# A change to a kernel

A Trainium2 kernel in raw Bass. Each change is traced through the code before it is run; then its result is given, and at the end why.

## The inputs

From the reference program:

~~~python
D_MODEL = 1024
BATCH = 1
SEQ = 512
DEPTH = 1
MEM_LEN = 256
HEAD_DIM = 64
ATTN_WIDTH = D_MODEL // 2
N_Q_HEADS = ATTN_WIDTH // HEAD_DIM
N_KV_HEADS = N_Q_HEADS // 4
Q_PER_KV = N_Q_HEADS // N_KV_HEADS
WINDOW = 128
BLOCK = 128
CONV_CH = D_MODEL // 4
CONV_WIDTH = 31
MEM_WIDTH = D_MODEL // 4
N_MEM_HEADS = MEM_WIDTH // HEAD_DIM
MIX_WIDTH = ATTN_WIDTH + CONV_CH + MEM_WIDTH
ROPE_THETA = 500000.0
ROPE_DIM = HEAD_DIM // 4
D_FF = 256 * math.ceil(8 * D_MODEL / 3 / 256)
EPS = 1e-6
Q_COLS = N_Q_HEADS * HEAD_DIM
KV_COLS = N_KV_HEADS * HEAD_DIM
GLU_COLS = 2 * CONV_CH
MQ_COLS = N_MEM_HEADS * HEAD_DIM
IN_COLS = Q_COLS + 2 * KV_COLS + GLU_COLS + MQ_COLS
SPLITS = [Q_COLS, Q_COLS + KV_COLS, Q_COLS + 2 * KV_COLS, Q_COLS + 2 * KV_COLS + GLU_COLS]
DEPTH_2 = 2
N_MIXERS = 2
N_HEADS = 16
N_KV_HEADS_2 = 4
GROUP = N_HEADS // N_KV_HEADS_2
IDX_HEADS = 8
IDX_DIM = 64
TOPK_MAX = 256
Q_BLOCK = 128
ROPE_THETA_2 = 10000.0
CONV_WIDTH_2 = 3
NORM_EPS = 1e-6
def setup_inputs(seed=0):
    out = dict(first_inputs(seed))
    for name, value in second_inputs(seed + 1).items():
        if name != "x":
            out[name + "_2"] = value
    return out
def setup_inputs(seed=0):
    import zlib
    import numpy as np
    out = dict(_drawn_inputs(seed))
    spreads = {}
    factors = {'g_q': 7.972,
     'g_k': 7.877,
     'sinks': 64.0,
     'b_dw': 3.859,
     'g_conv_ln': 2.918,
     'b_conv_ln': 8.0,
     'g_mem': 8.0,
     'g_mq': 8.0,
     'g_mk': 8.0,
     'norm1_g_2': 4.602,
     'norm2_g_2': 7.299,
     'attn_q_norm_g_2': 8.0,
     'attn_k_norm_g_2': 8.0,
     'idx_k_ln_g_2': 8.0,
     'idx_k_ln_b_2': 8.0}
    for name, (base, spread) in spreads.items():
        noise = np.random.default_rng([zlib.crc32(name.encode()), seed]).standard_normal(out[name].shape)
        drawn = base * np.exp(spread * noise) if base else spread * noise
        out[name] = __import__('jax').numpy.asarray(drawn.astype(out[name].dtype))
    for name, factor in factors.items():
        out[name] = (out[name] * factor).astype(out[name].dtype)
    return out
~~~

## The kernel

This version passes the check below. Parts that the changes do not touch are left out, as marked.

~~~python
from contextlib import ExitStack
import math
import numpy as np
import concourse.bass as bass
from concourse import mybir
ALU = mybir.AluOpType
ACT = mybir.ActivationFunctionType
F32 = mybir.dt.float32
F32R = mybir.dt.float32r
BF16 = mybir.dt.bfloat16
I32 = mybir.dt.int32
AX_X = mybir.AxisListType.X
P = 128
T = 512
D = 1024
KC = D // P
FF = 2816
FC = FF // P
M = 256
TT = T // P
MT = M // P
# ... lines 22 to 32 left out
CONV_A = 31
# ... lines 34 to 65 left out
    def at(self, key):
        assert self.keys[self.given] == key, (key, self.keys[self.given])
        self.given += 1
        return self.sem
def build(nc, A, out):
    ctx = ExitStack()
    with ctx:
# ... lines 73 to 91 left out
        (matsA, _, qnA, ropA, memx, mh_hi, mh_lo, qA, kA, vA, mq, mk, mv, _, glu, conv, sig, pA, pTA, hsA, hrA,
         ident16A, mask16A, qscA, qnsA, osbA) = stage_memory([
            ("matsA", NMATS, F32), ("roomA", 2 * P, F32), ("qnA", 2 * T, F32), ("ropA", 2 * T, F32), ("memx", KC * M, F32), ("mh_hi", KC * M, F32R), ("mh_lo", KC * M, F32R),
            ("qA", 4 * T, F32), ("kA", T, F32), ("vA", TT * 2 * HV, F32), ("mq", 2 * T, F32), ("mk", 2 * M, F32),
            ("mv", 2 * MT * 2 * HV, F32), ("roomA2", 2 * T, F32), ("glu", 2 * (PAD_A + T), F32),
            ("conv", 2 * T, F32), ("sig", T, F32), ("pA", 4 * M, F32),
            ("pTA", 4 * M, F32), ("hsA", 2 * T, F32), ("hrA", T, F32),
            ("ident16A", P, BF16), ("mask16A", 2 * P, BF16), ("qscA", 64, F32), ("qnsA", 64, F32), ("osbA", 4 * P, F32)])
        _, outA_lo, outA_hi = stage_memory([("under_outA", 4 * P, F32), ("outA_lo", KC * T, F32R), ("outA_hi", KC * T, F32R)])
        (matsB, _, qB, kB, vB, qi, ki, _, dmask, score, relu, pB, pTB, qnB, hsB, hrB, ropB, kraw,
         ident16B, mask16B, qscB, qnsB, osbB) = \
            stage_memory([
                ("matsB", NMATS, F32), ("roomB", 2 * P, F32), ("qB", 8 * T, F32), ("kB", 2 * T, F32), ("vB", TT * 4 * HV, F32),
                ("qi", 4 * T, F32), ("ki", T, F32), ("roomB2", 2 * T, F32), ("dmask", 9 * P, BF16),
                ("score", 9 * P, F32), ("relu", 2 * T, F32), ("pB", 4 * T, F32),
                ("pTB", 4 * T, F32), ("qnB", 2 * T, F32), ("hsB", 2 * T, F32), ("hrB", T, F32), ("ropB", 2 * T, F32),
# ... lines 108 to 134 left out
        def chunk(t, k, width=T):
            return t[:, k * width:(k + 1) * width]
# ... lines 137 to 144 left out
        PAIRS_A = [("win", j, b) for j in range(4) for b in range(TT)] + [("mem", j, b) for j in range(2) for b in range(TT)]
        PAIRS_B = [("dsa", j, b) for b in range(TT) for j in range(8)]
        TILES_A = ["g0", "a0", "kA", "g1", "a1", "vA", "qA0", "qA1", "qA2", "qA3", "mq0", "mq1",
                   "mk0", "mk1", "mv0", "mv1"]
        TILES_B = ["ki", "wi", "qi0", "qi1", "qi2", "qi3", "vB0", "vB1", "kB0", "kB1"] + [f"qB{t}" for t in range(8)]
        first_job, at = {}, 0
        for stage, count in (("ffn0", UP_JOBS + DOWN_JOBS), ("mixA", len(TILES_A)), ("outA", KC),
                             ("ffn1", UP_JOBS + DOWN_JOBS), ("mixB", len(TILES_B)), ("outB", KC),
# ... lines 153 to 187 left out
        h_lo_done = sem("h_lo_done")
# ... lines 189 to 217 left out
        def has_norm(t):
            return t[:2] in ("kA", "qA", "mq", "mk", "kB", "qB", "ki")
        def has_rope(t):
            return t[:2] in ("kA", "qA", "kB", "qB", "ki", "qi")
        def is_token_major(t):
            return t[:2] in ("vA", "mv", "vB", "wi")
        def is_query(t):
            return t[:2] in ("qA", "mq", "qB")
        HEADS = [t for t in TILES_A + TILES_B if has_norm(t) or has_rope(t)]
        NORMS = [t for t in HEADS if has_norm(t) and not is_query(t)]
        SQUARES = [t for t in HEADS if has_norm(t)]
        SCALED = [t for t in HEADS if is_query(t) or t[:2] == "qi"]
        def step_of_rope(t):
            if t == "ki":
                return 6
            at = (TILES_A if t in TILES_A else TILES_B).index(t)
# ... lines 234 to 237 left out
        ROPES = [t for tiles in (TILES_A, TILES_B) for m in range(len(tiles) + 4) for t in ropes_at(tiles, m)]
# ... lines 239 to 241 left out
        h_scaled = Marks(sem("h_scaled"), SCALED)
# ... lines 243 to 249 left out
        h_sin = Marks(sem("h_sin"), ROPES)
# ... lines 251 to 254 left out
        def before_in_ring(t):
            mine, n = ring_of(t)
            return mine[n - 2] if n >= 2 else None
        def straight(t):
            if t in RINGED:
                return chunk(qnA if t in TILES_A else qnB, ring_of(t)[1] % 2)
            return {"kA": pA[:, 0:T], "ki": kraw[:, :], "kB0": chunk(pB, 2), "kB1": chunk(pB, 3)}[t]
        def turned(t):
            if t in RINGED:
                return chunk(pTA if t in TILES_A else pTB, ring_of(t)[1] % 2)
            return {"kA": pA[:, T:2 * T], "ki": chunk(pTB, 2), "kB0": chunk(pTB, 2), "kB1": chunk(pTB, 3)}[t]
        def rot_sem(t):
            if t in RINGED:
                n = ring_of(t)[1]
                return rot_ring[n % 2 + (0 if t in TILES_A else 2)], 64 * (n // 2 + 1)
            return rot_key[t], 64
        def norm_columns(t, which):
            n = [u for u in NORMS if (u in TILES_A) == (t in TILES_A)].index(t)
            hr, count = (hrA if t in TILES_A else hrB), (2 * MT if t[:2] == "mk" else 2 * TT)
            return hr[:, which * 64 + n * 8:which * 64 + n * 8 + count]
        evac = Marks(sem("evac"), [t for t in TILES_A + TILES_B if is_token_major(t) or t == "ki" or t[0] == "g"])
        TURNED = [t for t in TILES_A + TILES_B if is_token_major(t)]
        v_turned = Marks(sem("v_turned"), TURNED)
        v_done = Marks(sem("v_done"), TURNED)
        def tile_bank(t):
            if t in TILES_B:
                return bank(TILES_B.index(t) % 4)
            m = TILES_A.index(t)
            return bank({0: 0, 1: 1, 2: 3, 3: 5}.get(m, (m + 1) % 2))
        def turn_bank(t):
            return bank(6) if t in TILES_A else tile_bank(t)
        def features_of(t):
            if t == "vA":
                return sig[:, :]
            if t[:2] == "mv":
                return sig[:, int(t[2]) * M:(int(t[2]) + 1) * M]
            return relu[0:8, 0:T] if t == "wi" else chunk(pB, int(t[2]))
        glu_done = Marks(sem("glu_done"), ["a0", "a1"])
        QUERIES = [t for t in TILES_A if is_query(t)], [t for t in TILES_B if is_query(t)]
        PAIRS = PAIRS_A + PAIRS_B
        HALVES = [pair + (half,) for pair in PAIRS for half in range(2)]
        GROUPS = [("a", n) for n in range(len(PAIRS_A) // 2)] + [("b", n) for n in range(len(PAIRS_B) // 2)]
        def keys_of(pair):
            return {"win": P if pair[2] == 0 else 2 * P, "mem": M, "dsa": (pair[2] + 1) * P}[pair[0]]
# ... lines 299 to 326 left out
        u_pt_act = Marks(sem("u_pt_act"), [p for p in PAIRS if not kept_by_dve(p)])
# ... lines 328 to 332 left out
        o_out = Marks(sem("o_out"), GROUPS)
# ... lines 334 to 336 left out
        G_ORDER = GROUPS[:len(PAIRS_A) // 2] + ["c0", "c1"] + GROUPS[len(PAIRS_A) // 2:]
        g_hi = Marks(sem("g_hi"), G_ORDER)
        g_lo = Marks(sem("g_lo"), G_ORDER)
        IDX = [(b, h) for b in range(1, TT) for h in range(8)]
        i_score = Marks(sem("i_score"), IDX)
        i_relu = Marks(sem("i_relu"), IDX)
        i_sum = Marks(sem("i_sum"), IDX)
        TOPS = []
        for b in range(1, TT):
# ... lines 346 to 354 stand in the diff
        def index_step(m):
            return index_slot(m, 0) + index_slot(m, 1)
        starts = {1: 0, 2: 2 * P, 3: 5 * P}
        TAB = ["ang", "turns", "whole", "r1p", "r1", "r2p", "r2", "r3p", "r3", "clamp"]
        d_conv = Marks(sem("d_conv"), [(t, c) for c in range(2) for t in range(CONV_A)])
        d_misc = Marks(sem("d_misc"),
                       ["g0_scaled", "a0_scaled", "onesA", "ident16A", "mask16A", "mem_rstd"] +
# ... lines 362 to 364 left out
        a_misc = Marks(sem("a_misc"),
                       ["sink8", ("tabA", "sin"), ("tabA", "abs"), ("tabA", "cos"), "mem_std", "mem_hi", "stdA",
                        "conv_sq0", "conv_sq1", "conv_std", "conv_y0", "conv_y1",
                        ("tabB", "sin"), ("tabB", "abs"), ("tabB", "cos"), "stdB"])
# ... lines 369 to 382 left out
        def after(eng, marks, key):
            eng.wait_ge(marks.sem, marks.value[key])
# ... lines 385 to 389 left out
        def _(sp):
            def load(first, i, step, src):
                slot, width = first % RING, src.shape[-1]
                sp.wait_ge(w_lo_done, i * step + (first + 1))
                sp.dma_start(w_raw[:, slot * WT:slot * WT + width], src).then_inc(w_in[slot], 16)
            def tile_of(w, n):
                return A[w][bass.ds(n, 1), :, :].rearrange("a p n -> (a p) n")
            def up_tile(n, i, s):
                load(first_job[f"ffn{n}"] + s, i, 4, tile_of(f"{('gate', 'up')[s % 2]}{n}", i * 2 + s // 2))
            def ffn(n):
# ... lines 400 to 403 left out
                with sp.Fori(1, FC // 2) as i:
                    for s in range(4):
                        up_tile(n, i, s)
                with sp.Fori(0, KC) as j:
                    for s in range(4):
                        load(J + UP_JOBS + s, j, 4,
                             A[f"down{n}"][bass.ds(j, 1), :, DOWN_CUTS[s] * P:DOWN_CUTS[s + 1] * P]
                             .rearrange("a p n -> (a p) n"))
            def project(stage, count):
                J = first_job[stage]
                with sp.Fori(0, count // 4) as i:
                    for s in range(4):
                        load(J + s, i, 4, tile_of(WEIGHTS[stage], i * 4 + s))
            sp.dma_start(cols[:, :], A["cols"]).then_inc(consts_in, 16)
            for k in range(KC):
                if k < 2:
                    up_tile(0, 0, k)
                sp.dma_start(chunk(x, k), A["x"][k]).then_inc(x_in[k], 16)
# ... lines 422 to 424 left out
            sp.dma_start(identity[:, :], A["mats"][:, 0:P]).then_inc(identity_in, 16)
            def swap_halves(t):
                if t in TILES_A:
                    sp.wait_ge(swaps_cleared, 1)
                if t in RINGED:
                    after(sp, h_scaled, t)
                    if before_in_ring(t):
                        after(sp, h_sin, before_in_ring(t))
                else:
                    after(sp, h_normed, t)
                    if t == "kB0":
                        after(sp, h_sin, "ki")
                half = 8 if t in TILES_A else HD // 2
                for head in range(0, P, HD):
                    for to, of in ((head, head + half), (head + half, head)):
                        sp.dma_start(turned(t)[to:to + half, :], straight(t)[of:of + half, :]).then_inc(rot_sem(t)[0], 16)
            def mixer(tiles, mix, last, weights):
                J = first_job[mix]
                for j in range(len(tiles) + KC):
                    if j < len(tiles):
                        width = KC * 8 if tiles[j] == "wi" else WT
                        if tiles is TILES_B and j in (4, 5):
                            after(sp, shift_acc, (3, j - 4, KC - 1))
                        load(J + j, 0, 4, A[weights][j, :, 0:width])
                    else:
                        load(J + j, 0, 4, A[WEIGHTS[last]][j - len(tiles)])
# ... lines 451 to 456 left out
            mixer(TILES_B, "mixB", "outB", "w_mix_b")
# ... lines 458 to 461 left out
            for j in range(KC):
                sp.wait_ge(x_done, 8 * 7 + j + 1)
                sp.dma_start(out[j], chunk(x, j)).then_inc(out_done, 16)
            sp.wait_ge(out_done, 16 * KC)
        @block.gpsimd
        def _(pool):
            def ada_load(n, piece):
                pool.wait_ge(ada_sum_done, n * 8 + (2 * piece + 2))
                src = A["ada_w"][bass.ds(n, 1), :, piece * 2 * ADA:(piece + 1) * 2 * ADA]
# ... lines 471 to 486 left out
            def tables(which, positions, freq, turn):
                pool.wait_ge(ada_sum_done, 8 * ADA_PER_FFN * turn + 4)
                if turn == 2:
                    after(pool, h_roped, "qA3")
                pool.dma_start(tab_one.bitcast(I32), A[positions]).then_inc(pos_in, 16)
                pool.wait_ge(pos_in, 16 * turn)
                def did(step):
                    return g_misc.at((which, step))
                def stands(step):
                    after(pool, g_misc, (which, step))
# ... lines 497 to 503 left out
                for part, step, before in ((PI_A, "r1", "whole"), (PI_B, "r2", "r1"), (PI_C, "r3", "r2")):
                    stands(before)
                    pool.tensor_scalar(tab_sin, tab_two, part, None, ALU.mult).then_inc(did(step + "p"), 1)
                    stands(step + "p")
                    pool.tensor_tensor(tab_one, tab_one, tab_sin, ALU.subtract).then_inc(did(step), 1)
# ... lines 509 to 516 left out
            pool.memset(pA[:, T:2 * T], 0.0).then_inc(swaps_cleared, 1)
            pool.dma_start(memx[:, :], A["mem"]).then_inc(stage_in, 16)
            pool.dma_start(matsA[:, :], A["mats"]).then_inc(stage_in, 16)
            def halve_memory(part, done, before):
                after(pool, g_misc, before)
                pool.tensor_tensor(qA[:, 0:part * M], qA[:, 0:part * M], qA[:, part * M:2 * part * M], ALU.add)\
# ... lines 523 to 534 stand in the diff
                    after(pool, a_misc, "mem_hi")
                    for k in range(4):
                        low = pool.tensor_tensor(chunk(mh_lo, k), chunk(memx, k), f32(chunk(mh_hi, k)), ALU.subtract)
                    low.then_inc(mem_low, 1)
            after(pool, h_roped, "qA3")
# ... lines 540 to 544 left out
            pool.dma_start(matsB[:, :], A["mats"]).then_inc(stage_in, 16)
            for j in range(LEAD, len(TILES_B) + KC):
                split(first_job["mixB"] + j)
            after(pool, h_roped, "qB7")
            ada_steps(2)
        @block.tensor
        def _(pe):
            def product(ready, dest, pairs, first, last):
                for n, ((s_hi, s_lo), (m_hi, m_lo)) in enumerate(pairs):
# ... lines 554 to 557 left out
                    mm = pe.matmul(dest, s_lo, m_hi, start=False, stop=last and n == len(pairs) - 1)
# ... lines 559 to 562 left out
            def take(first, i=0, step=4):
                pe.wait_ge(w_lo_done, i * step + (first + 1 + RING))
# ... lines 565 to 585 left out
            def first_two(js, n, pairs=1):
# ... lines 587 to 594 left out
                for pair in range(pairs):
                    last = pair == pairs - 1
                    take(js + 2 * pair + 1)
                    for k in range(KC):
# ... lines 599 to 607 left out
                        if (pair, k) == TOTAL_AT.get(n):
                            norm_total(n)
                        if (pair, k) == SPREAD_AT.get(n):
                            norm_spread(n)
            def ffn(n):
                J = first_job[f"ffn{n}"]
                N = 2 * n
                def up(i, modulation, first=False, normed_first=None):
                    if first:
                        first_two(J, N, RAW_PAIRS.get(N, 1))
                    if normed_first == 0:
                        pe.wait_ge(hid_done, i * 2 + (n * FC + 1))
                        take(J + 1, i)
                        for k in range(KC):
                            pe.wait_ge(h_lo_done, N * KC + k + 1)
# ... lines 623 to 626 left out
                    for s in range(2 * RAW_PAIRS.get(N, 1) if first else 2 if normed_first == 0 else 0, 4):
# ... lines 628 to 630 left out
                        ready = (lambda k: pe.wait_ge(h_lo_done, N * KC + k + 1)) if s == normed_first else None
# ... lines 632 to 641 left out
                def down(i):
                    for s in range(8):
                        tile, part = s // 4, s % 4
                        js = J + UP_JOBS + s
                        pe.wait_ge(hid_lo_done, n * FC + DOWN_CUTS[part + 1] + 2)
                        if part == 0:
                            pe.wait_ge(x_done, i * 2 + (8 * (2 * n + 1) + tile - 1))
                        take(js, i, 8)
                        c0, c1 = DOWN_CUTS[part], DOWN_CUTS[part + 1]
                        product(None, bank(4 + tile),
                                [(weights(js, c - c0), (chunk(hid_hi, c), chunk(hid_lo, c))) for c in range(c0, c1)],
                                part == 0, part == 3).then_inc(job_done, 1)
# ... lines 654 to 688 left out
            def freed(tiles, m):
                if m < 4:
                    return
                t = tiles[m - 4] if tiles is TILES_B else tiles[{4: 1, 5: 0}.get(m, m - 2)]
                if is_token_major(t):
                    after(pe, v_done if tiles is TILES_B else evac, t)
# ... lines 695 to 698 left out
                elif is_query(t) or t[:2] == "qi":
                    after(pe, h_scaled, t)
                else:
                    after(pe, h_gained, t)
            def tile_job(tiles, stage, m, n_norm, between):
# ... lines 704 to 706 left out
                ready = (lambda k: pe.wait_ge(h_lo_done, n_norm * KC + k + 1)) if m == 2 else None
# ... lines 708 to 711 left out
                for k in range(KC):
                    if ready:
                        ready(k)
                    if mem:
                        mm = product(None, dest[:, 0:M], [(weights(js, k), (chunk(mh_hi, k, M), chunk(mh_lo, k, M)))],
# ... lines 717 to 725 left out
            def turn_tile(tiles, m):
# ... lines 727 to 731 left out
                rows, blocks = (8 if t == "wi" else P), (MT if t[:2] == "mv" else TT)
# ... lines 733 to 736 left out
            def head_sum(t, mats):
                after(pe, h_sq, t)
                n = h_sq.value[t] - 1
                hs = hsA if mats is matsA else hsB
                if is_query(t):
                    if t == "qB0":
                        after(pe, h_std, "kB1")
                    if t == "qA0":
                        after(pe, a_misc, "mem_std")
# ... lines 746 to 756 left out
                for b in range(MT if t[:2] == "mk" else TT):
# ... lines 758 to 761 left out
            def head_spread(t):
# ... lines 763 to 768 left out
                    after(pe, h_normed, h_normed.keys[h_normed.value[t] - 2])
                rstd = norm_columns(t, 1)
                for b in range(MT if t[:2] == "mk" else TT):
                    for half in range(2):
                        mm = pe.matmul(bank(5)[half * HD:(half + 1) * HD, b * P:(b + 1) * P],
# ... lines 774 to 782 stand in the diff
                        score(pairs[u])
                    if 2 <= u < len(pairs) + 2:
                        turn(pairs[u - 2])
                    if 3 <= u < len(pairs) + 3:
                        values(pairs[u - 3])
                    if u >= 5 and u % 2 == 1:
                        group_turn(group_of(pairs[u - 4]))
                    sums(u)
# ... lines 791 to 808 left out
            def pair_turn(pair, p, width, mats):
                X, n = PAIRS.index(pair), keys_of(pair)
                if X >= 1:
                    kept_before(PAIRS[X - 1])
                for half, to in enumerate(turned_places(pair)):
                    after(pe, u_exp, pair + (half,))
                    at = (2 * (X % 2) + half) * width
                    for c in range(n // P):
                        mm = pe.transpose(to[:, c * P:(c + 1) * P], p[:, at + c * P:at + (c + 1) * P], mats[:, 0:P])
                mm.then_inc(u_turned.at(pair), 1)
# ... lines 819 to 839 left out
            def group_turn(group):
                G = GROUPS.index(group)
                osb, mats = (osbA, matsA) if group[0] == "a" else (osbB, matsB)
# ... lines 843 to 854 left out
            pe.wait_ge(stage_in, 32)
            def betweenA(m, part):
                if part == 0 and m >= 2 and TILES_A[m - 2] in h_normed.value:
                    head_spread(TILES_A[m - 2])
                if part == 0 and is_token_major(TILES_A[m - 1]):
# ... lines 860 to 866 stand in the diff
                                       start=True, stop=True)
                    mm.then_inc(p_misc.at("mem_total"), 1)
                if part == 1 and m == 7:
                    after(pe, d_misc, "mem_rstd")
                    after(pe, h_normed, "kA")
                    for q in range(MT):
                        mm = pe.matmul(bank(5)[:, q * P:(q + 1) * P], hrA[:, 64 + 40 + q:64 + 41 + q].to_broadcast([P, P]),
# ... lines 874 to 878 left out
            def sumsA(u):
# ... lines 880 to 884 left out
                if u == 5:
                    after(pe, a_misc, "conv_sq1")
# ... lines 887 to 891 left out
                if u == len(PAIRS_A) + 2:
                    out_chunk("outA", 0, oA_hi, oA_lo, ("a", 1), True)
                    after(pe, d_misc, "conv_rstd")
                    for b in range(TT):
                        mm = pe.matmul(bank(5)[:, b * P:(b + 1) * P],
                                       hrA[:, 64 + 32 + b:64 + 32 + b + 1].to_broadcast([P, P]), identity[:, :],
# ... lines 898 to 901 left out
            def scoreA(pair):
                kind, j, b = pair
                if PAIRS_A.index(pair) == 1:
# ... lines 905 to 907 left out
                if b == 0 and kind == "mem":
                    after(pe, h_normed, f"mk{j}")
                    after(pe, h_scaled, f"mq{j}")
                    after(pe, v_done, f"mv{j}")
                if kind == "win":
                    n, lo = (P, 0) if b == 0 else (2 * P, (b - 1) * P)
                    pair_score(pair, lambda rows: qA[rows, j * T + b * P:j * T + (b + 1) * P],
                               lambda rows: kA[rows, lo:lo + n], ident16A[:, :], mask16A[:, 2 * P - n:2 * P])
                else:
                    pair_score(pair, lambda rows: mq[rows, j * T + b * P:j * T + (b + 1) * P],
                               lambda rows: mk[rows, j * M:(j + 1) * M], None, None)
            def valuesA(pair):
                kind, j, b = pair
                if kind == "win":
                    pair_values(pair, pTA, M, lambda half: [vA[:, (2 * q + half) * HV:(2 * q + half + 1) * HV]
                                                            for q in ([b] if b == 0 else [b - 1, b])])
                else:
# ... lines 925 to 932 stand in the diff
            out_chunk("outA", 5, oA_hi, oA_lo, "c1", last=True)
            out_rest("outA", 2, oA_hi, oA_lo)
            ffn(1)
            first_two(first_job["mixB"], 3)
            pe.wait_ge(stage_in, 48)
            def index_pair(pair):
                I = IDX.index(pair[0])
# ... lines 940 to 949 left out
            def betweenB(m, part):
                if part == 0 and m == 5:
                    head_spread("ki")
                if part == 0 and TILES_B[m - 2] in h_normed.value and m > 4:
                    head_spread(TILES_B[m - 2])
                if part == 0 and m == 3:
                    after(pe, evac, "ki")
                    pe.matmul(bank(6), matsB[:, P:2 * P], kraw[:, :], start=True, stop=True)\
                        .then_inc(p_misc.at("ki_total"), 1)
                if part == 1 and m == 3:
                    turn_tile(TILES_B, 1)
                if part == 0 and is_token_major(TILES_B[m - 1]) and m > 2:
                    turn_tile(TILES_B, m - 1)
                if part == 0 and has_norm(TILES_B[m - 1]):
                    head_sum(TILES_B[m - 1], matsB)
                if part == 0 and m == 4:
                    head_sum("ki", matsB)
                if index_slot(m, part):
                    index_pair(index_slot(m, part))
            for m in range(2, len(TILES_B)):
                tile_job(TILES_B, "mixB", m, 3, betweenB)
            betweenB(len(TILES_B), 0)
            def scoreB(pair):
                _, j, b = pair
                n = (b + 1) * P
                if b == 0:
                    after(pe, h_roped, f"qB{j}")
# ... lines 977 to 979 left out
                pair_score(pair, lambda rows: qB[rows, j * T + b * P:j * T + (b + 1) * P],
                           lambda rows: kB[rows, (j // 4) * T:(j // 4) * T + n], ident16B[:, :],
                           dmask[:, at:at + n] if b else mask16B[:, P:2 * P])
            def valuesB(pair):
                _, j, b = pair
                pair_values(pair, pTB, T, lambda half: [vB[:, ((j // 4) * 2 * TT + 2 * q + half) * HV:
                                                           ((j // 4) * 2 * TT + 2 * q + half + 1) * HV]
                                                        for q in range(b + 1)])
            def sumsB(u):
                if u == len(PAIRS_B) + 2:
# ... lines 990 to 998 stand in the diff
            ffn(2)
            J = first_job["mixC"]
            role_done = (c_done, z_done, y_done)
            first_two(J, 5)
            for i in range(2):
                for q in range(0 if i else 2, 12):
                    ready = (lambda k: pe.wait_ge(h_lo_done, 5 * KC + k + 1)) if (i, q) == (0, 2) else None
# ... lines 1006 to 1012 left out
        def _(act):
            def split(first, i, step):
                slot = first % RING
                act.wait_ge(w_in[slot], i * (16 * step // RING) + 16 * (first // RING + 1))
                act.wait_ge(job_done, i * step + (first + 1))
                act.activation(chunk(w_hi, slot, WT), chunk(w_raw, slot, WT), ACT.Copy).then_inc(w_hi_done, 1)
            def lead(first, i=0, step=4):
                if first + LEAD < JOBS or step > 4:
                    split(first + LEAD, i, step)
# ... lines 1022 to 1048 left out
            def tables(which, sign):
                after(act, g_misc, (which, "clamp"))
                act.activation(tab_sin, tab_one, ACT.Sin, scale=sign).then_inc(a_misc.at((which, "sin")), 1)
                act.activation(tab_two, tab_one, ACT.Abs).then_inc(a_misc.at((which, "abs")), 1)
                after(act, a_misc, (which, "abs"))
                act.activation(tab_cos, tab_two, ACT.Sin, bias=tiny[:, 1:2], scale=-1.0)\
                    .then_inc(a_misc.at((which, "cos")), 1)
            def ffn(n, shift, next_gain=None):
                norm(2 * n, shift)
                J = first_job[f"ffn{n}"]
                def up(i, first=False):
                    for s in range(4):
# ... lines 1061 to 1069 left out
                        elif first and s % 2 == 0 and u < RAW_PAIRS.get(2 * n, 0):
# ... lines 1071 to 1114 left out
            def head_square(t, hs, src=None):
                n = h_sq.value[t] - 1
                W = M if t[:2] == "mk" else T
# ... lines 1118 to 1120 left out
            def head_scale(t, gain, dest):
                if t in RINGED and before_in_ring(t):
                    after(act, h_sin, before_in_ring(t))
                act.activation(dest, tile_bank(t), ACT.Copy, scale=gain).then_inc(h_scaled.at(t), 1)
            def head_gain(t, gain, dest):
                if t == "kB0":
                    after(act, v_turned, "vB1")
                W = M if t[:2] == "mk" else T
                act.activation(dest, tile_bank(t)[:, 0:W], ACT.Copy, scale=gain).then_inc(h_gained.at(t), 1)
            def keep_tile(t, m, dest, scale=1.0):
                after(act, v_turned, t)
                of = turn_bank(t)[:, 0:{"mv": M, "wi": TT * 8}.get(t[:2], T)]
# ... lines 1133 to 1137 left out
            def query_std(which, count):
                after(act, sq_read, QUERIES[which == "B"][-1])
                act.activation(qstd[:, 0:count], bank(4 if which == "B" else 7)[:, 0:count], ACT.Sqrt, bias=tiny[:, 0:1],
                               scale=1.0 / HD).then_inc(a_misc.at("std" + which), 1)
            def head_std(t):
                after(act, sq_read, t)
                std = norm_columns(t, 0)
                at = 64 + 8 * (h_std.value[t] - 1)
                act.activation(std, bank(4)[:, at:at + std.shape[-1]], ACT.Sqrt, bias=tiny[:, 0:1], scale=1.0 / HD)\
# ... lines 1147 to 1169 left out
            def attention(pairs, p, width, pT, qsc, others):
                for u in range(len(pairs) + 5):
                    if 2 <= u < len(pairs) + 2 and not kept_by_dve(pairs[u - 2]):
                        keep_turned(pairs[u - 2], pT, width)
                    if u < len(pairs):
                        exp_pair(pairs[u], p, width, qsc)
                        if u % 2 and pairs[u][0] == "win":
                            sink_exp(group_of(pairs[u]))
                    if u >= 5 and u % 2 == 1:
                        group_high(group_of(pairs[u - 4]))
                    others(u)
            act.wait_ge(consts_in, 16)
            act.activation(c_act[:, :], col("c", 0, KC), ACT.Silu).then_inc(prep, 1)
            act.activation(sink8[:, :], col("sinks", 0, 8), ACT.Copy).then_inc(a_misc.at("sink8"), 1)
# ... lines 1184 to 1203 left out
            for m in range(2, len(TILES_A) + 1):
# ... lines 1205 to 1212 left out
                elif t[:2] == "mk":
                    head_gain(t, col("g_mk"), chunk(mk, int(t[2]), M))
                elif t in ("vA", "mv0", "mv1"):
# ... lines 1216 to 1219 left out
                    act.activation(features_of(t), tile_bank(t)[:, 0:T if t == "vA" else M], ACT.Copy)\
# ... lines 1221 to 1230 left out
                if t[:2] == "mv":
                    keep_tile(t, m - 1, values_place(mv, int(t[2]) * 2 * MT, 2 * MT))
                if m == 6:
                    after(act, p_misc, "mem_total")
                    act.activation(hrA[:, 40:40 + MT], bank(7)[:, 64:64 + MT], ACT.Sqrt, bias=tiny[:, 0:1], scale=1.0 / D)\
                        .then_inc(a_misc.at("mem_std"), 1)
                if m == 9:
                    after(act, d_misc, ("mem", KC - 1))
                    act.activation(mh_hi[:, :], memx[:, :], ACT.Copy).then_inc(a_misc.at("mem_hi"), 1)
                if m == 13:
                    query_std("A", 8 * len(QUERIES[0]))
            def conv_part(u):
                if u == 4:
                    for c in range(2):
                        after(act, d_misc, f"ctr{c}")
                        act.activation(chunk(hsA, c), chunk(conv, c), ACT.Square).then_inc(a_misc.at(f"conv_sq{c}"), 1)
                if u == 25:
                    after(act, p_misc, "conv_var")
                    act.activation(hrA[:, 32:32 + TT], bank(5)[:, 0:TT], ACT.Sqrt, bias=tiny[:, 0:1], scale=1.0 / (2 * P))\
                        .then_inc(a_misc.at("conv_std"), 1)
                if u == 26:
                    for c in range(2):
                        after(act, d_misc, f"conv_n{c}")
                        act.activation(chunk(conv, c), chunk(conv, c), ACT.Silu, bias=col("cln_b", c))\
                            .then_inc(a_misc.at(f"conv_y{c}"), 1)
                if u == 27:
                    for c in range(2):
                        after(act, a_misc, f"conv_y{c}")
                        act.activation(oA_hi[4 + c], chunk(conv, c), ACT.Copy).then_inc(g_hi.at(f"c{c}"), 1)
            exp_table()
            attention(PAIRS_A, pA, M, pTA, qscA, conv_part)
# ... lines 1262 to 1269 left out
            for m in range(2, len(TILES_B) + 1):
                t = TILES_B[m - 1]
# ... lines 1272 to 1274 left out
                if t[:2] in ("qB", "qi"):
                    head_scale(t, col("g_q2") if t[:2] == "qB" else 1.0, straight(t))
# ... lines 1277 to 1284 left out
                if m < len(TILES_B):
# ... lines 1286 to 1297 left out
                for b, h in index_step(m):
                    n = (b + 1) * P
                    I = IDX.index((b, h))
                    after(act, i_score, (b, h))
                    after_nth(act, i_sum, I - 2)
                    act.activation(relu[:, (I % 2) * T:(I % 2) * T + n], bank(6 + I % 2)[:, 0:n], ACT.Relu)\
# ... lines 1304 to 1329 left out
        def _(dve):
            def split(first, i=0, step=4):
                slot = first % RING
                dve.wait_ge(w_hi_done, i * step + (first + 1))
# ... lines 1334 to 1342 left out
            def clear_sum(r):
                if r:
                    dve.wait_ge(h_lo_done, KC * r)
                dve.memset(ssum[:, :], 0.0).then_inc(ss_done, 1)
            def update_x(r, j, b, gates, job, i, step):
                dve.wait_ge(job_done, i * step + (job + 1 + RING))
# ... lines 1349 to 1368 left out
            def norm(n, gain, shift):
# ... lines 1370 to 1372 left out
                dve.reciprocal(token_rstd[:, :], token_std[:, :]).then_inc(rstd_done, 1)
# ... lines 1374 to 1385 left out
                for k in range(KC + 1):
                    if k < KC:
                        if k >= ring:
                            dve.wait_ge(h_lo_done, KC * n + k - ring + 1)
# ... lines 1390 to 1395 left out
                    if k:
                        dve.wait_ge(h_hi_done, KC * n + k)
                        dve.scalar_tensor_tensor(chunk(h_lo, k - 1), chunk(tmp, (k - 1) % ring), shift[:, k - 1:k],
                                                 f32(chunk(h_hi, k - 1)), ALU.add, ALU.subtract)\
                            .then_inc(h_lo_done, 1)
# ... lines 1401 to 1414 left out
            def ffn(n, gain, shift, gates, next_gain=None):
# ... lines 1416 to 1433 left out
                def up(i, modulation, first=False):
                    for s in range(4):
# ... lines 1436 to 1444 left out
                        raw = first and u < RAW_PAIRS.get(2 * n, 0)
# ... lines 1446 to 1448 left out
                        elif raw and s % 2 == 0:
                            dve.wait_ge(h_lo_done, KC * (2 * n + 1))
# ... lines 1451 to 1526 left out
            def narrow(which, mats, ident, mask):
                at = MATS["mask"][0]
                dve.tensor_copy(ident[:, :], mats[:, 0:P]).then_inc(d_misc.at("ident16" + which), 1)
                dve.tensor_copy(mask[:, :], mats[:, at:at + 2 * P]).then_inc(d_misc.at("mask16" + which), 1)
            def head_rstd(t):
                after(dve, h_std, t)
                dve.reciprocal(norm_columns(t, 1), norm_columns(t, 0)).then_inc(h_rstd.at(t), 1)
            def head_norm(t, dest):
                W = M if t[:2] == "mk" else T
# ... lines 1536 to 1544 left out
            def head_rope(t, rop, dest):
                before = ROPES.index(t) - 1
                after(dve, h_scaled if t in RINGED else h_normed, t)
                after_nth(dve, h_roped, before)
                dve.tensor_tensor(chunk(rop, 0), straight(t), tab_cos, ALU.mult)
                dve.wait_ge(*rot_sem(t))
                dve.tensor_tensor(chunk(rop, 1), turned(t), tab_sin, ALU.mult).then_inc(h_sin.at(t), 1)
                after(dve, h_sin, t)
                dve.tensor_tensor(dest, chunk(rop, 0), chunk(rop, 1), ALU.add).then_inc(h_roped.at(t), 1)
            def query_inverse(which, count, qsc, qns):
                after(dve, a_misc, "std" + which)
                dve.reciprocal(qinv[:, 0:count], qstd[:, 0:count]).then_inc(d_misc.at("qinv" + which), 1)
# ... lines 1557 to 1585 left out
            def group_norm(group, osb):
# ... lines 1587 to 1590 left out
                if first_pair(group)[0] == "win":
# ... lines 1592 to 1595 left out
                    dve.reciprocal(inverse, total).then_inc(o_inv.at(group), 1)
                else:
                    dve.reciprocal(inverse, out_[:, :, HD:HV].rearrange("p u d -> p (u d)")).then_inc(o_inv.at(group), 1)
# ... lines 1599 to 1608 left out
            def attention(pairs, qns, pT, width, osb, others):
                for u in range(len(pairs) + 5):
                    if u < len(pairs):
                        pair_max(pairs[u], qns)
                    if 2 <= u < len(pairs) + 2 and kept_by_dve(pairs[u - 2]):
                        keep_turned(pairs[u - 2], pT, width)
                    if u >= 4 and u % 2 == 0 and u - 4 < len(pairs):
                        group_norm(group_of(pairs[u - 4]), osb)
                    if u >= 6 and u % 2 == 0:
                        group_low(group_of(pairs[u - 6]))
                    others(u)
# ... lines 1620 to 1652 left out
            taps = [(t, c) for c in range(2) for t in range(CONV_A)]
            def conv_tap(t, c):
                src = glu[:, c * (PAD_A + T) + t:c * (PAD_A + T) + t + T]
                w = col("w_dw", c * CONV_A + t)
                if t == 0:
                    after(dve, glu_done, f"a{c}")
                    dve.tensor_scalar(bank(2 + c), src, w, col("b_dw", c), ALU.mult, ALU.add).then_inc(d_conv.at((t, c)), 1)
                else:
                    after(dve, d_conv, (t - 1, c))
                    dve.scalar_tensor_tensor(chunk(conv, c) if t == CONV_A - 1 else bank(2 + c), src, w, bank(2 + c),
                                             ALU.mult, ALU.add).then_inc(d_conv.at((t, c)), 1)
            done = 0
            for m in range(2, len(TILES_A) + 1):
                t = TILES_A[m - 1]
                if t == "a0":
                    a0 = glu[:, PAD_A:PAD_A + T]
                    dve.wait_ge(job_done, J + m + RING)
                    dve.tensor_tensor(a0, bank(1), ssum[:, :], ALU.mult).then_inc(d_misc.at("a0_scaled"), 1)
                    after(dve, evac, "g0")
                    after(dve, d_misc, "a0_scaled")
# ... lines 1673 to 1679 stand in the diff
                    dve.tensor_tensor(glu[:, PAD_A + T + PAD_A:2 * (PAD_A + T)], sig[:, :], tile_bank(t),
# ... lines 1681 to 1701 stand in the diff
                if m == 14:
                    query_inverse("A", 8 * len(QUERIES[0]), qscA, qnsA)
            def conv_part(u):
                if u == 3:
                    after(dve, p_misc, "conv_total")
# ... lines 1707 to 1709 left out
                if u == 26:
                    after(dve, a_misc, "conv_std")
                    dve.reciprocal(hrA[:, 64 + 32:64 + 32 + TT], hrA[:, 32:32 + TT]).then_inc(d_misc.at("conv_rstd"), 1)
# ... lines 1713 to 1721 left out
            after(dve, a_misc, "sink8")
            attention(PAIRS_A, qnsA, pTA, M, osbA, conv_part)
# ... lines 1724 to 1730 left out
            dve.tensor_tensor(relu[0:8, 0:T], bank(1)[0:8, :], ssum[0:8, :], ALU.mult).then_inc(d_misc.at("wi_scaled"), 1)
            def index_sum(b, h):
                n = (b + 1) * P
                I = IDX.index((b, h))
                s = score[:, starts[b]:starts[b] + n]
                r = relu[:, (I % 2) * T:(I % 2) * T + n]
                w = wi[:, b * 8 + h:b * 8 + h + 1]
                after(dve, i_relu, (b, h))
                if h == 0:
                    dve.tensor_scalar(s, r, w, None, ALU.mult).then_inc(i_sum.at((b, h)), 1)
                else:
                    after(dve, i_sum, (b, h - 1))
                    dve.scalar_tensor_tensor(s, r, w, s, ALU.mult, ALU.add).then_inc(i_sum.at((b, h)), 1)
            def take_top(b, r):
                n = (b + 1) * P
                s = score[:, starts[b]:starts[b] + n]
                if r == 0:
                    after(dve, i_sum, (b, 7))
                    at = MATS["mask"][0] + P
                    dve.tensor_tensor(s[:, n - P:n], s[:, n - P:n], matsB[:, at:at + P], ALU.add)\
# ... lines 1751 to 1754 left out
                dve.match_replace(s, top8[:, :], s, TAKEN).then_inc(top.at((b, r, "take")), 1)
                if r == ROUNDS - 1:
                    after(dve, top, (b, r, "take"))
                    dve.tensor_scalar(dmask[:, starts[b]:starts[b] + n], s, TAKEN / 2, MASKED, ALU.is_gt, ALU.mult)\
                        .then_inc(top.at((b, "mask")), 1)
# ... lines 1760 to 1766 stand in the diff
                        .then_inc(d_misc.at("ki_ctr"), 1)
                n = "ki" if m == 4 else TILES_B[m - 2]
                if n in h_rstd.value and m > 4:
                    head_rstd(n)
                if m == 4:
                    after(dve, a_misc, ("tabB", "cos"))
                for r in ropes_at(TILES_B, m):
                    head_rope(r, ropB, ki[:, :] if r == "ki" else
                              chunk({"kB": kB, "qB": qB, "qi": qi}[r[:2]], int(r[2])))
                if m == 4:
                    head_rstd("ki")
                for b, r in ROUND_LIST[done:done + TOPS_AT.get(m, 0)]:
                    take_top(b, r)
                done += TOPS_AT.get(m, 0)
                for b, h in index_step(m):
                    index_sum(b, h)
# ... lines 1783 to 1790 stand in the diff
            ffn(2, geff[:, KC:2 * KC], modc[:, 3 * KC:4 * KC], modc[:, 5 * KC:6 * KC], geff[:, 2 * KC:3 * KC])
            norm(5, geff[:, 2 * KC:3 * KC], modc[:, 6 * KC:7 * KC])
            for l in range(2):
                dve.memset(zc[:, l * (PAD_B + T):l * (PAD_B + T) + PAD_B], 0.0)
# ... lines 1795 to 1863 left out
def layout(v):
# ... lines 1865 to 1885 left out
    a["mem"] = np.ascontiguousarray(g["mem"][0].T.reshape(KC, P, M).transpose(1, 0, 2)).reshape(P, KC * M)
# ... lines 1887 to 1927 left out
~~~

## The check

Each version is built for the chip and then run in the instruction-level simulator with its race detector on. The run must end, and the outputs must be finite and agree with the reference within bounds. A version can fail by a data race, a semaphore race, a deadlock, NaN or inf, wrong values, a read of memory that it has not written, or a refusal by the build. The simulator fills memory that was never written with NaN and refuses most reads of bytes that still belong to an earlier tile.

## Change 1, to the kernel above

~~~diff
--- before.py
+++ after.py
@@ -346,9 +346,9 @@
             TOPS += [(b, "tri")] + [(b, r, s) for r in range(ROUNDS) for s in ("max", "take")] + [(b, "mask")]
         top = Marks(sem("top"), TOPS)
         ROUND_LIST = [(b, r) for b in range(1, TT) for r in range(ROUNDS)]
-        TOPS_AT = {9: 4, 10: 4, 11: 3, 12: 3, 13: 4, 14: 3, 15: 3, 16: 3, 17: 3}
+        TOPS_AT = {9: 3, 10: 3, 11: 2, 12: 3, 13: 3, 14: 3, 15: 3, 16: 3, 17: 2}
         TOP_EARLY = sum(TOPS_AT.values())
-        TAPS_AT = {2: 5, 3: 6, 4: 6, 5: 6, 6: 6, 7: 6, 8: 2, 9: 4, 10: 4, 11: 4, 12: 4, 13: 4, 14: 3, 15: 2}
+        TAPS_AT = {2: 3, 3: 3, 4: 6, 5: 6, 6: 5, 7: 6, 8: 3, 9: 5, 10: 5, 11: 5, 12: 4, 13: 4, 14: 4, 15: 3}
         def index_slot(m, part):
             at = 4 * (m - 6) + 2 * part - 2
             return IDX[max(at, 0):at + 2] if 0 <= at < len(IDX) else []
@@ -523,12 +523,11 @@
                     .then_inc(g_misc.at(done), 1)
             for j in range(LEAD, len(TILES_A) + KC):
                 split(first_job["mixA"] + j)
-                if j == 4:
+                if j == 5:
                     pool.wait_ge(stage_in, 32)
-                    pool.wait_ge(h_lo_done, 2 * KC)
                     pool.tensor_tensor(qA[:, :], memx[:, :], memx[:, :], ALU.mult).then_inc(g_misc.at("mem_sq"), 1)
                     halve_memory(4, "mem_sum4", "mem_sq")
-                if j == 5:
+                if j == 6:
                     halve_memory(2, "mem_sum2", "mem_sum4")
                     halve_memory(1, "mem_sum", "mem_sum2")
                 if j == 11:
@@ -774,9 +773,10 @@
                                        rstd[:, 2 * b + half:2 * b + half + 1].to_broadcast([P, HD]), identity[:, :],
                                        start=True, stop=True)
                 mm.then_inc(h_spread.at(t), 1)
-            def attention(pairs, score, turn, values, sums):
+            def attention(pairs, score, turn, values, sums, std):
                 for u in range(len(pairs) + 5):
                     if u == 2:
+                        after(pe, a_misc, std)
                         after(pe, u_score, pairs[1])
                         idle(10)
                     if u < len(pairs):
@@ -860,7 +860,7 @@
                     turn_tile(TILES_A, m - 1)
                 if part == 0 and has_norm(TILES_A[m - 1]):
                     head_sum(TILES_A[m - 1], matsA)
-                if part == 1 and m == 5:
+                if part == 0 and m == 6:
                     after(pe, g_misc, "mem_sum")
                     for q in range(MT):
                         mm = pe.matmul(bank(7)[:, 64 + q:65 + q], qA[:, q * P:(q + 1) * P], ones[:, 0:1],
@@ -925,8 +925,7 @@
                     pair_values(pair, pTA, M, lambda half: [mv[:, (2 * (j * MT + q) + half) * HV:
                                                                (2 * (j * MT + q) + half + 1) * HV] for q in range(MT)])
             take(first_job["outA"] + 1)
-            after(pe, a_misc, "stdA")
-            attention(PAIRS_A, scoreA, lambda pair: pair_turn(pair, pA, M, matsA), valuesA, sumsA)
+            attention(PAIRS_A, scoreA, lambda pair: pair_turn(pair, pA, M, matsA), valuesA, sumsA, "stdA")
             out_chunk("outA", 6, oA_hi, oA_lo, ("a", 9))
             out_chunk("outA", 7, oA_hi, oA_lo, ("a", 11))
             out_chunk("outA", 4, oA_hi, oA_lo, "c0")
@@ -990,9 +989,9 @@
                     for k in range(6):
                         out_chunk("outB", k, oB_hi, oB_lo, ("b", 12 + k // 2), k == 0)
             take(first_job["outB"] + 1)
-            after(pe, a_misc, "stdB")
+            after(pe, h_scaled, "qB7")
             after(pe, i_relu, IDX[-1])
-            attention(PAIRS_B, scoreB, lambda pair: pair_turn(pair, pB, T, matsB), valuesB, sumsB)
+            attention(PAIRS_B, scoreB, lambda pair: pair_turn(pair, pB, T, matsB), valuesB, sumsB, "stdB")
             out_chunk("outB", 6, oB_hi, oB_lo, ("b", 15))
             out_chunk("outB", 7, oB_hi, oB_lo, ("b", 15), last=True)
             out_rest("outB", 4, oB_hi, oB_lo)
@@ -1673,7 +1672,6 @@
                     dve.tensor_tensor(a0, sig[:, :], a0, ALU.mult).then_inc(glu_done.at(t), 1)
                     ones_beside(vA, 2 * TT)
                     ones_beside(mv, 4 * MT).then_inc(d_misc.at("onesA"), 1)
-                    narrow("A", matsA, ident16A, mask16A)
                 if t == "a1":
                     after(dve, evac, "g1")
                     dve.wait_ge(job_done, J + m + RING)
@@ -1681,21 +1679,23 @@
                                       ALU.mult).then_inc(glu_done.at(t), 1)
                 if TILES_A[m - 2] in h_rstd.value:
                     head_rstd(TILES_A[m - 2])
+                if m == 6:
+                    narrow("A", matsA, ident16A, mask16A)
+                if m == 7:
+                    after(dve, a_misc, "mem_std")
+                    dve.reciprocal(hrA[:, 64 + 40:64 + 40 + MT], hrA[:, 40:40 + MT]).then_inc(d_misc.at("mem_rstd"), 1)
+                for step, c in taps[done:done + TAPS_AT.get(m, 0)]:
+                    conv_tap(step, c)
+                done += TAPS_AT.get(m, 0)
                 if ropes_at(TILES_A, m) == ["kA"]:
                     after(dve, a_misc, ("tabA", "cos"))
                 for r in ropes_at(TILES_A, m):
                     head_rope(r, ropA, kA[:, :] if r == "kA" else chunk(qA, int(r[2])))
-                if m == 7:
-                    after(dve, a_misc, "mem_std")
-                    dve.reciprocal(hrA[:, 64 + 40:64 + 40 + MT], hrA[:, 40:40 + MT]).then_inc(d_misc.at("mem_rstd"), 1)
                 if m == 8:
                     after(dve, p_misc, "mem_spread")
                     for k in range(KC):
                         dve.scalar_tensor_tensor(chunk(memx, k, M), chunk(memx, k, M), col("g_mem", k), bank(5)[:, 0:M],
                                                  ALU.mult, ALU.mult).then_inc(d_misc.at(("mem", k)), 1)
-                for step, c in taps[done:done + TAPS_AT.get(m, 0)]:
-                    conv_tap(step, c)
-                done += TAPS_AT.get(m, 0)
                 n = TILES_A[m - 2]
                 if n in h_normed.value:
                     head_norm(n, straight(n) if n == "kA" else chunk(mk, int(n[2]), M))
@@ -1760,7 +1760,7 @@
             ones_beside(vB, 4 * TT).then_inc(d_misc.at("onesB"), 1)
             narrow("B", matsB, ident16B, mask16B)
             done = 0
-            for m in range(2, len(TILES_B) + 2):
+            for m in range(2, len(TILES_B) + 1):
                 if m == 2:
                     after(dve, p_misc, "ki_total")
                     dve.scalar_tensor_tensor(kraw[:, :], bank(6), -1.0 / HD, kraw[:, :], ALU.mult, ALU.add)\
@@ -1783,8 +1783,10 @@
                 if n in h_normed.value and m > 3:
                     head_norm(n, straight(n))
             def topB(u):
-                for b, r in ROUND_LIST[TOP_EARLY + u - 6:TOP_EARLY + u - 5] if u >= 6 else []:
+                for b, r in ROUND_LIST[TOP_EARLY + u - 1:TOP_EARLY + u] if u >= 1 else []:
                     take_top(b, r)
+                if u == 3:
+                    head_rope("qB7", ropB, chunk(qB, 7))
             query_inverse("B", 8 * len(QUERIES[1]), qscB, qnsB)
             attention(PAIRS_B, qnsB, pTB, T, osbB, topB)
             project("outB", 4, modc[:, 2 * KC:3 * KC], geff[:, KC:2 * KC])
~~~

### Trace

1. Hunks in order.
- `TOPS_AT` and `TAPS_AT` get new counts.
- Pool's memory squares and halvings (`qA`, `mem_sq`, `mem_sum*`) move from j = 4, 5 to j = 5, 6, and the `h_lo_done` wait goes.
- PE `attention` takes `std` and waits for it at u == 2.
- `mem_total` (bank 7, columns 64 on) moves from m = 5 part 1 to m = 6 part 0.
- The calls pass "stdA"/"stdB". The B call first waits for `h_scaled` "qB7".
- DVE `narrow("A")` moves from a0 to m == 6. `mem_rstd` and the taps go ahead of the ropes.
- The DVE B loop ends one trip earlier (m = 18). `topB` starts at u = 1, and `head_rope("qB7", ...)` runs at u == 3.

2. Taps. The new counts accumulate as 3, 6, 12, 18, 23, 29, 32, 37, 42, 47, 51, 55, 59, 62, and `taps` holds 2 × 31 = 62. The first c = 1 tap is number 31, reached at m = 8. `a1` is index 4, so its `glu_done` comes at m = 5. Bank 3, also the kA tile's bank, is now used for taps later than before (m = 8, where it was m = 7). `d_conv` order is still that of the list. This closes.

3. Top rounds. The old counts sum to 30, the new to 25. Old round 30 came at u = 6; new round 25 comes at u = 1. Both slices give index u + 24, so from u = 6 on each u takes the same round as before. Every mask therefore keeps its old deadline or better. The slice with `TOP_EARLY` = 25 continues `done` = 25 without gap or repeat, so the `top` keys stay in order.

4. Pool's removed wait. Is `qA` still free of earlier stage data when Pool writes it at j = 5? Printed guards: ACT's split of a job waits `job_done, i * step + (first + 1)`, and consumers of job J wait for J + 1 + RING, so splitting job 5 needs job 5 - RING done. RING's value and Pool's own split waits are left out. If RING is 4, mixA job 1 is done. The printed lines show no failure here.

5. Memory total. PE at m = 6 part 0 waits for `mem_sum`, which Pool makes after split(6). Does that split need PE beyond m = 6? It needs job 6 - RING, long finished. ACT's `mem_std` is in its m == 6 trip, DVE's `mem_rstd` at m = 7, PE's spread at m = 7 part 1. The chain runs forward. The `d_misc` list has "ident16A", "mask16A", "mem_rstd" in that order, and DVE issues `narrow` at m = 6 and the reciprocal at m = 7, so the `at` assertion holds.

6. PE `std` wait. Scores 0 and 1 of B can now start before the query deviations have been read (bank 4). The score banks are left out. The turns and values start at u = 2 or later, behind the wait. DVE's `query_inverse` needs only ACT's `query_std`, so there is no cycle. For B, bank 1 (qB7, index 17 % 4) is read by `head_scale`, and the new `h_scaled` wait covers that read. No fault follows from the printed lines.

7. The dropped B trip. `TILES_B` has 18 tiles, so the last trip was m = 19. There `n` = "qB7", a query and so not in `NORMS`; `index_step(19)` starts at 50, beyond 24 entries; `TOPS_AT.get(19)` is 0. What is left is the rope of qB7, presumably the only one at that step (`step_of_rope`'s remaining lines are left out). Its re-issue at u = 3 comes after all others, as `ROPES` order wants.
Does PE starve? `scoreB` for pair 7 (j = 7, b = 0) waits for `h_roped` "qB7" at u = 7, while DVE's u = 3 needs only score 3. No deadlock.

8. What does the late rope read? `straight("qB7")` is in `qnB` and `turned("qB7")` in `pTB`: `chunk(pTB, ring_of(t)[1] % 2)`. `straight` lists only kA, ki, kB0 and kB1 as unringed, so B's ring is qi0..3, qB0..7. qB7 is n = 11, n % 2 = 1, so its bytes are `pTB[:, 512:1024]`. SP writes them with four DMAs in `swap_halves`, and `rot_sem` must reach 64 · (11 // 2 + 1) = 384. The only printed consumer of that count for qB7 is `dve.wait_ge(*rot_sem(t))` inside `head_rope`.

9. Who else writes `pTB` before u = 3? Attention B is called with `pTB`, width T, on both evacuating engines. At u = 2, `keep_turned(pairs[0], pTB, T)` runs, on DVE if `kept_by_dve`, else on ACT. Its body is left out. The printed twin, `pair_turn`, places a half at `(2 * (X % 2) + half) * width`, and `pTB` is 4·T wide, which is two pairs × two halves × T. By that layout pair 0, half 1 lands at (0 + 1) · 512 = 512, n = 128: `pTB[:, 512:640]`, inside qB7's turned chunk.

10. Is that write ordered against the swap DMA and the rope's read?
- Formerly yes. DVE waited for `rot_sem` and read the chunk at m = 19, before any `pair_max`. The exponent, the turn and `keep_turned` follow `pair_max` through semaphores.
- Now `pair_max(pairs[0])` is issued at u = 0 with no wait for `rot_sem` or `h_sin` of qB7. PE's new wait is for `h_scaled` "qB7", which only lets SP begin the swap; it does not say the DMA has landed. PE's `h_roped` wait for j = 0 covers the ropes up to qB0, not qB7's.

So the keep of pair 0 and SP's DMA into the same columns have nothing between them. If ACT keeps pair 0, its write is also not ordered before or after DVE's `tensor_tensor` on `turned`. If DVE keeps it, the DMA is still unordered, since the wait comes a step later. The Trainium skill's DMA page says that only the full completion count shows the data has landed, and that count is awaited too late.

11. Values as well: on the likely timing the DMA lands first, the keep overwrites columns 512–639, and at u = 3 the rope multiplies probabilities by `tab_sin` for qB7's first token block. Conversely a late DMA would corrupt pair 0's probabilities. Other inputs of the rope: `ropB` has no printed attention use, and Pool's `ada_steps(2)` still waits for `h_roped` "qB7".

12. Weighing. The counts, the memory chain and the mark orders hold. The moved rope leaves a swap buffer live in `pTB` while attention refills it. That is an unordered access pair on any schedule, seen by the race detector before the final comparison. The remaining doubt is the unprinted placement in `keep_turned`: a layout keeping b = 0 halves out of chunk 1 would clear it. The forecast is a data race, with wrong values as its consequence.

Verdict before the run: it fails with a data race (chance of passing: 24 in 100).

### Result

The version failed with a data race.

~~~text
RaceCondition: Single-core race (core 0)
WRITE(pTB) without proper synchronization with prior op WRITE(pTB) that updates rot_ring3 to 336, but this WRITE only waited on rot_ring3 >= 320. The prior op is SDMA packets on HWDGE queue of SP (qSPDynamicHW) engines 0,1,2,3,4,5,6,7,8,9,10,11,12,13,14,15 (#287 on engine 0).
Prior Instruction I-448 :  SP DMACopy wait:S[h_sin]>=18 out=[dt.float32@pTB_set+512:[[2048, 32], [1, 512]]] in=[dt.float32@qnB_set+33280:[[1024, 32], [1, 512]]] queue=qSPDynamicHW mode=Copy oob_is_err=True cce_op=AluOpType.bypass single_packet=False ant_dge_precooked=False  update:S[rot_ring3]+=16
Current Instruction I-8216 : ACT Activation wait:S[o_out]>=12 out=[dt.float32@pTB_set:[[2048, 128], [512, 2], [1, 128]]] in=[dt.float32@ps_set+2048:[[4096, 128], [512, 2], [1, 128]], 0, 1, 0] func=ActivationFunctionType.Copy  update:S[u_pt_act]++1
~~~

## Trying a fix

Steps 9 and 10 found it: SP's prior write at `pTB` 512 raises `rot_ring3` to 336, while ACT's current keep is ordered only behind qB5's 320; qB7 needs 384. A repair must finish the rope's read before `turn(pairs[0])`; a PE wait needs the rope issued before u == 3.

~~~diff
--- before.py
+++ after.py
@@ -974,4 +974,6 @@
                 if b == 0:
                     after(pe, h_roped, f"qB{j}")
+                    if j == 2:
+                        after(pe, h_sin, "qB7")
                 if b and j == 0:
                     after(pe, top, (b, "mask"))
@@ -1786,5 +1788,5 @@
                 for b, r in ROUND_LIST[TOP_EARLY + u - 1:TOP_EARLY + u] if u >= 1 else []:
                     take_top(b, r)
-                if u == 3:
+                if u == 1:
                     head_rope("qB7", ropB, chunk(qB, 7))
             query_inverse("B", 8 * len(QUERIES[1]), qscB, qnsB)
~~~

DVE waits for 384 and reads the chunk before raising `h_sin`; PE waits for it at score 2, ahead of `turn(pairs[0])`, so pair 0's keep follows both accesses. At u == 1 DVE needs only score 1, so no cycle arises. The rope stays inside attention. Left to doubt are the unprinted bodies of `pair_max` and `keep_turned` and a second fault that the first hid, such as the early scores' banks. Chance of passing: 86 in 100.

The patched version passed the check.

The run confirms that the race is gone; the patched version was not run on a chip. The patch cures the fault, giving up the rope's place at `if u == 3:`. "A repair must finish the rope's read before `turn(pairs[0])`" is too strong: before pair 0's `keep_turned` suffices, by an ACT wait, say. "DVE needs only score 1" omits the rope's `h_scaled` and `rot_sem` waits, with `pair_max` left out. Neither hunk was tested alone.

## Why change 1 failed

The deciding rule, from the message and the DMA page, is that a later write over a DMA's destination must be ordered behind that DMA's completion, shown here by the full completion count. Formerly, apparently, the trip m = 19 awaited it before attention; `ropes_at` is left out. A chip could give wrong values (not run): a late DMA could overwrite probabilities, and an early one could let the rope read probabilities.

The trace in hindsight. Steps 8 to 10 decided it, and the message bears them out.

Step 3's "Every mask therefore keeps its old deadline or better" does not follow: rounds 25–29 now run at u = 1 to 5, later than before, earlier rounds slip too (round 3 goes from m = 9 to m = 10), and `ROUNDS` is not printed. Step 9 inferred the placement from `pair_turn`; the message's columns, 0–127 and 512–639, bear it out for a keep by ACT. They and the wait on `o_out` fit pair 0, which the message does not name. Step 7's "presumably the only one" rested on left-out rope lines, and step 4 on a guessed RING. Step 7's "DVE's u = 3 needs only score 3" also omits the rope's `h_scaled` and `rot_sem` waits. Step 11's timing was a guess; its wrong values would follow from the same fault, which the patched version lacks, but the failing run reported only the race. The patched version keeps the changes of steps 2 to 6 and the dropped trip of step 7, with the rope re-issued at u = 1, and passes.

To carry over. When a consumer that holds the only wait on a DMA's completion count is moved later, list every other access to that DMA's destination that can now come before the wait, including the next phase's reuse of a scratch buffer.
